# A change to a kernel

A Trainium2 kernel in raw Bass. Each change is traced through the code before it is run; then its result is given, and at the end why.

## The inputs

From the reference program:

~~~python
D_MODEL = 1024
BATCH = 1
SEQ = 256
DEPTH = 1
N_META = 16
NORM_EPS = 1e-6
HG_HEADS = 8
HG_DK = D_MODEL // HG_HEADS
HG_DV = D_MODEL // HG_HEADS
HG_WIDTH = HG_HEADS * HG_DK
HG_CHUNK = 16
MLA_HEADS = 8
QK_NOPE = 128
QK_ROPE = 64
V_HEAD = 128
Q_LORA = 256
KV_LORA = 256
ROPE_THETA = 10000.0
ATTN_BLOCK = 128
FFN_HIDDEN = ((8 * D_MODEL + 3 * 256 - 1) // (3 * 256)) * 256
IN_SIZES = (HG_WIDTH, HG_WIDTH, HG_WIDTH, HG_WIDTH,
            Q_LORA, KV_LORA, QK_ROPE,
            D_MODEL, D_MODEL)
IN_COLS = sum(IN_SIZES)
DEPTH_2 = 2
D_MIX = D_MODEL
D_CONV = D_MIX // 2
CONV_WIDTH = 31
N_HEADS = 8
HEAD_DIM = 64
D_ATTN = N_HEADS * HEAD_DIM
N_IDX_HEADS = 8
IDX_DIM = 64
TOPK_MAX = 256
Q_BLOCK = 64
POS_BLOCK = 128
LN_EPS = 1e-5
IDX_SCALE = IDX_DIM ** -0.5
IDX_W_SCALE = N_IDX_HEADS ** -0.5
DEEPNORM_ALPHA = (2.0 * DEPTH_2) ** 0.25
DEEPNORM_BETA = (8.0 * DEPTH_2) ** -0.25
D_IN = sum(IN_SIZES_2)
_drawn_inputs = setup_inputs
def setup_inputs(seed=0):
    out = dict(first_inputs(seed))
    for name, value in second_inputs(seed + 1).items():
        if name != "x":
            out[name + "_2"] = value
    return out
def setup_inputs(seed=0):
    import zlib
    import numpy as np
    out = dict(_drawn_inputs(seed))
    spreads = {}
    factors = {'b_gate': 6.228,
     'lb_logits': 2.87,
     'q_a_norm_g': 4.014,
     'kv_a_norm_g': 3.595,
     'ffn_post_g': 2.691,
     'conv_b_2': 8.0,
     'conv_ln_g_2': 8.0,
     'conv_ln_b_2': 8.0,
     'post_ln_g_2': 3.706,
     'post_ln_b_2': 4.009}
    for name, (base, spread) in spreads.items():
        noise = np.random.default_rng([zlib.crc32(name.encode()), seed]).standard_normal(out[name].shape)
        drawn = base * np.exp(spread * noise) if base else spread * noise
        out[name] = __import__('jax').numpy.asarray(drawn.astype(out[name].dtype))
    for name, factor in factors.items():
        out[name] = (out[name] * factor).astype(out[name].dtype)
    return out
~~~

## The kernel

This version passes the check below. Parts that the changes do not touch are left out, as marked.

~~~python
from contextlib import ExitStack
import numpy as np
import concourse.bass as bass
from concourse import mybir
F32 = mybir.dt.float32
F32R = mybir.dt.float32r
U32 = mybir.dt.uint32
ALU = mybir.AluOpType
ACT = mybir.ActivationFunctionType
P = 128
META = 16
SEQ = 256
L = META + SEQ
D = 1024
DC = D // P
HEADS = 8
EPS_RMS = 1e-6
EPS_LN = 1e-5
NEG = -3.0e38
BIG = 3.0e38
LORA = 256
NOPE, ROPE, VDIM = 128, 64, 128
MLA_SCALE = float(NOPE + ROPE) ** -0.5
FFN = 2816
FC = FFN // P
FFN_ITEMS = FFN // 256
LEVELS = 7
GATE_COL = 4 * D + 2 * LORA + ROPE
DEPTH2 = 2
CONV_C = 512
CC = CONV_C // P
TAPS = 31
HD = 64
TOPK = min(256, L // 4)
ROUNDS = -(-TOPK // 8)
IDX_SCALE = float(HD) ** -0.5
IDX_W_SCALE = float(HEADS) ** -0.5
ATT_SCALE = float(HD) ** -0.5
ALPHA = (2.0 * DEPTH2) ** 0.25
COL2 = dict(a=0, g=512, zc=1024, q=1536, k=2048, v=2560, za=3072, qi=3584, ki=4096)
KEY_CHUNKS = [(0, 128), (128, 128), (256, 16)]
CONST = {}
# ... lines 43 to 47 left out
N_CONST = _at
def shape_constants():
    c = np.zeros((P, N_CONST), np.float32)
    def put(name, a):
        at, n = CONST[name]
        c[:a.shape[0], at:at + n] = a
# ... lines 54 to 75 left out
VEC_LIST = [("mix_pre_g", 8), ("mix_post_g", 8), ("ffn_pre_g", 8), ("ffn_post_g", 8), ("b_gate", 16),
            ("lb_logits", 16), ("hg_norm_g", 1), ("q_a_norm_g", 2), ("kv_a_norm_g", 2),
            ("conv_b_2", 8), ("conv_ln_g_2", 8), ("conv_ln_b_2", 8), ("post_ln_g_2", 16), ("post_ln_b_2", 16)]
VEC = {}
# ... lines 80 to 83 left out
N_VEC = _at
TAP_COL = [N_VEC, N_VEC + TAPS * CC]
N_COLS = N_VEC + 2 * TAPS * CC
SLOTS = 3
ITEM_N = 2048
def items(name, n):
    return [(f"{name}{i}", 1) for i in range(n)]
STREAM = (items("c", 2) + [("kpe", 2)] + items("hg", 2) + items("wqb", 2) + items("wkvb", 2) + items("hg", 16)[2:]
# ... lines 92 to 97 left out
def pieces(item):
    if item.startswith("ffo"):
        return [(P, 0, 0, 6, P), (P, 6, 0, 5, P)]
    if item == "kpe":
        return [(2 * ROPE, 0, 0, DC, 2 * ROPE)]
    if item[2:] == "kw":
        return [(2 * HD + HEADS, 0, 0, DC, 2 * HD), (2 * HD + HEADS, 0, 2 * HD, DC, HEADS)]
    return [(2 * P, 0, 0, DC, P), (2 * P, 0, P, DC, P)]
PAIRS, PIECE_N = 4, DC * P
PIECES = [(n, m) for n, _ in STREAM if not n.startswith(("wqb", "wkvb")) for m in range(len(pieces(n)))]
SPLIT = {x: i for i, x in enumerate(PIECES)}
MLA_N = 2 * HEADS
DSA_N = [3 * HEADS, 2 * HEADS]
DSA_LAG = 2
CLN_STEP = [n - 4 for n in DSA_N]
def part(name, c):
    return f"{name}{c // 2}", c % 2
def ffi_chunk(j, up):
    return f"ffi{j // 2 * 2 + up}", j % 2
def z_chunks(l, s):
    n = DSA_N[l] + DSA_LAG + 1
    return [("zc" if z < 4 else "za", z % 4) for z in range(s * 8 // n, (s + 1) * 8 // n)]
ORDER = [("start", i) for i in range(12)]
# ... lines 121 to 138 left out
CHUNK = {c: i for i, c in enumerate(ORDER)}
SLOT, USE, PREV = {}, {}, {}
# ... lines 141 to 148 left out
ENDS = {g: SPLIT[x] for x, g in CHUNK.items() if x in SPLIT}
MLA_USED = dict(wqb0=("wqb", 9), wqb1=("wqb", 11), wkvb0=("wkvb", 12), wkvb1=("wkvb", 13))
def bass_blocks(nc, a, out):
    ctx = ExitStack()
    with ctx:
        def sb(name, shape, dt=F32):
            return ctx.enter_context(nc.sbuf_tensor(name, shape, dt))
        sems = {}
        def sem(name):
            if name not in sems:
                sems[name] = ctx.enter_context(nc.semaphore(name))
            return sems[name]
        ring = sb("ring", [P, SLOTS, ITEM_N])
        w_hi, w_lo = sb("w_hi", [P, PAIRS, PIECE_N], F32R), sb("w_lo", [P, PAIRS, PIECE_N], F32R)
        x_hi, x_lo = sb("x_hi", [P, DC, L], F32R), sb("x_lo", [P, DC, L], F32R)
        u_t = sb("u_t", [P, 4, L])
        const = sb("const", [P, N_CONST])
        MEANS = (D, LORA, P, CONV_C)
# ... lines 167 to 169 left out
        small = sb("small", [P, 64])
        hT = sb("hT", [P, DC, L])
        keep = sb("keep", [P, 2048])
        ZONE_A, ZONE_B = 10752, 13440
# ... lines 174 to 177 left out
        def in_zone(name, at, *shape):
            return nc.alloc_sbuf_tensor_at(name, [P, *shape], F32R, offset=zone_at + 4 * at)
        sq = sb("sq", [P, 2, L])
        nrm = sb("nrm", [P, 2, L])
        hg_rs = u_t[:, :, :].rearrange("p a b -> p (a b)")[:, 0:4 * SEQ].rearrange("p (a b) -> p a b", a=2)
        class Zone:
            def __init__(self, t, at=0):
                self.t, self.at = t, at
            def __call__(self, *shape):
                n = int(np.prod(shape))
                v = self.t[:, self.at:self.at + n]
                self.at += n
                if len(shape) == 2:
                    v = v.rearrange("p (a b) -> p a b", b=shape[1])
                if len(shape) == 3:
                    v = v.rearrange("p (a b c) -> p a b c", b=shape[1], c=shape[2])
                return v
        PS = ctx.enter_context(nc.psum_tensor("PS", [P, 8, 512], F32))
        def cst(name, rows=P):
            at, n = CONST[name]
            return const[0:rows, at:at + n]
        ident, rotm, cosT, sinT = cst("ident"), cst("rot"), cst("cos"), cst("sin")
        def vec(name, c):
            return cols[:, VEC[name] + c:VEC[name] + c + 1]
        eps_rms, eps_ln = small[:, 0:1], small[:, 1:2]
# ... lines 203 to 206 left out
        hg = z(HEADS, SEQ)
# ... lines 208 to 230 left out
        y_hg = Zone(zoneA, 3 * HEADS * L)(HEADS, SEQ)
        y_hi, y_lo = in_zone("y_hi", ZONE_A, DC, SEQ), in_zone("y_lo", ZONE_A + DC * SEQ, DC, SEQ)
# ... lines 233 to 248 left out
        szc, sza = z(CC, L), z(CC, L)
# ... lines 250 to 256 left out
        ycat = z(DC, L)
# ... lines 258 to 262 left out
        def slot(name):
            return ring[:, SLOT[name], :]
        def w_ready(eng, name):
            eng.wait_ge(sem(f"slot{SLOT[name]}_full"), USE[name])
        def piece_views(i):
            name, m = PIECES[i]
            width, row, col, rows, n = pieces(name)[m]
            src = slot(name)[:, row * width:(row + rows) * width].rearrange("p (k n) -> p k n", n=width)[:, :, col:col + n]
            return (src,) + tuple(w[:, i % PAIRS, 0:n * rows].rearrange("p (k n) -> p k n", n=n) for w in (w_hi, w_lo))
        def out_of_psum(eng, name, m=0):
            eng.wait_ge(sem("chunk_out"), CHUNK[name, m] + 1)
        def tap_weight(l, j, c):
            return cols[:, TAP_COL[l] + CC * j + c:TAP_COL[l] + CC * j + c + 1]
        Q_TILES = [(META, P, META + P), (META + P, P, L)]
        MLA_STEPS = [(h, *t) for h in range(HEADS) for t in Q_TILES]
        O_TILES = [[(0, META, META)] + Q_TILES, Q_TILES]
        TURN_BANKS = (6, 7, 2, 3)
        O_AT = {META: 0, META + P: 1, 0: 2}
        DSA_STEPS = [[(h, *t) for h in range(HEADS) for t in O_TILES[l]] for l in range(DEPTH2)]
        CAUSAL = {0: "causal_m", META: "causal_0", META + P: "causal_1"}
        block = ctx.enter_context(nc.Block())
        @block.sync
        def _(sp):
# ... lines 286 to 290 left out
            def free(name):
                before = PREV[name]
                if before in MLA_USED:
                    sp.wait_ge(sem("chunk_done"), CHUNK[MLA_USED[before]] + 1)
                elif before is not None:
                    sp.wait_ge(sem("w_lo"), SPLIT[before, len(pieces(before)) - 1] + 1)
            def full(name, ins):
                ins.then_inc(sem(f"slot{SLOT[name]}_full"), 16)
            def kview(w):
                return w.rearrange("(k p) n -> p k n", p=P)
            def load(name, w, n):
                k = w.shape[1]
                free(name)
                full(name, sp.dma_start(slot(name)[:, 0:k * n].rearrange("p (k n) -> p k n", k=k), w))
            w_in = kview(a["w_in"][0])
            def load_cols(name, w, count, c0=0, first=0):
                for i in range(first, count):
                    load(f"{name}{i}", w[:, :, c0 + i * 256:c0 + (i + 1) * 256], 256)
# ... lines 309 to 319 left out
            def load_twice(name, w, n, cols_):
                free(name)
                dst = slot(name)[:, 0:DC * (n + 64)].rearrange("p (k n) -> p k n", k=DC)
                full(name, sp.dma_start(dst[:, :, 0:64], w[:, :, cols_:cols_ + 64]))
                full(name, sp.dma_start(dst[:, :, 64:64 + n], w[:, :, cols_:cols_ + n]))
# ... lines 325 to 352 left out
        def _(pe):
            mm = nc.tensor.matmul
            def bank_free(g):
                if g >= 2:
                    pe.wait_ge(sem("chunk_out"), g - 1)
            def done(ins):
                ins.then_inc(sem("chunk_done"), 1)
            def linear(g, lhs, rhs, n, k=DC, rows=P, ready=None):
                bank_free(g)
                for i in range(k):
                    if ready:
                        ready(i)
                    last = mm(PS[0:rows, g % 2, 0:n], lhs(i), rhs(i), start=(i == 0), stop=(i == k - 1))
                done(last)
            def split_ready(i):
                pe.wait_ge(sem("w_lo"), i + 1)
            def three(out_, hi_w, lo_w, hi_x, lo_x, start, stop):
                mm(out_, hi_w, hi_x, start=start, stop=False)
                mm(out_, hi_w, lo_x, start=False, stop=False)
                return mm(out_, lo_w, hi_x, start=False, stop=stop)
            def chunk(name, m, x, t0=0, ready=None):
                g = CHUNK[name, m]
                split_ready(SPLIT[name, m])
# ... lines 376 to 385 left out
            def x_ready(tag):
                return lambda i: pe.wait_ge(sem(f"lo_{tag}"), i + 1)
            def mean_of(dim):
                return means[:, MEANS.index(dim), :]
            def norm_step(tag, c, count, bank, n, dim=D, first=0):
                pe.wait_ge(sem(f"sq_{tag}"), first + c + 1)
                mm(PS[:, bank, 0:n], mean_of(dim), sq[:, (first + c) % 2, 0:n], start=(c == 0),
                   stop=(c == count - 1)).then_inc(sem(f"sum_{tag}"), 1)
            def norm_sum(tag, count, bank, n, dim=D):
                for c in range(count):
                    norm_step(tag, c, count, bank, n, dim)
            def linear_norm(tag, chunks, n):
                for c, chunk in enumerate(chunks):
                    chunk()
                    if c:
                        norm_step(tag, c - 1, len(chunks), 2, n)
                norm_step(tag, len(chunks) - 1, len(chunks), 2, n)
            X = (x_hi, x_lo)
# ... lines 404 to 460 left out
            def rope(tag, i, src):
                if i >= 2:
                    pe.wait_ge(sem(f"{tag}_rope_out"), i - 1)
                mm(PS[:, 6 + i % 2, 0:src.shape[1]], rotm, src, start=True, stop=True)\
                    .then_inc(sem(f"{tag}_rope"), 1)
# ... lines 466 to 468 left out
            def attention_step(i, tag, steps, s_mm, o_mm, p_buf, pt_buf, probs, lag, o_banks):
                n = len(steps)
                if i < n:
                    if i >= 2:
                        pe.wait_ge(sem(f"{tag}_masked"), i - 1)
                    s_mm(steps[i], PS[:, 2 + i % 2, :]).then_inc(sem(f"{tag}_scores"), 1)
                j = i - lag
                if 0 <= j < n:
                    h, q0, nq, nk = steps[j]
                    pe.wait_ge(sem(f"{tag}_{probs}"), j + 1)
                    if j >= 2:
                        pe.wait_ge(sem(f"{tag}_pt_out"), j - 1)
                    for x, (k0, kn_) in enumerate(KEY_CHUNKS):
                        m = min(kn_, nk - k0)
                        if m > 0:
                            last = nc.tensor.transpose(PS[0:m, 4 + j % 2, x * P:x * P + nq],
                                                       p_buf[0:nq, j % (lag + 1), k0:k0 + m], ident[0:nq, 0:nq])
                    last.then_inc(sem(f"{tag}_pt"), 1)
                j = i - lag - 1
                if 0 <= j < n:
                    h, q0, nq, nk = steps[j]
                    pe.wait_ge(sem(f"{tag}_pt_out"), j + 1)
                    if j >= len(o_banks):
                        pe.wait_ge(sem(f"{tag}_o_out"), j + 1 - len(o_banks))
                    used = [(x, min(kn_, nk - k0)) for x, (k0, kn_) in enumerate(KEY_CHUNKS) if nk > k0]
                    for x, m in used:
                        last = o_mm(h, x, m, nq, PS[:, o_banks[j % len(o_banks)], :], pt_buf[0:m, j % 2, x * P:x * P + nq],
                                    dict(start=(x == 0), stop=(x == used[-1][0])))
                    last.then_inc(sem(f"{tag}_o"), 1)
            def mla_scores(step, b):
                h, q0, nq, nk = step
                r = slice(64 * (h % 2), 64 * (h % 2) + 64)
                mm(b[:, 0:nk], qn[:, h, q0 - META:q0 - META + nq], kn[:, h, 0:nk], start=True, stop=False)
                return mm(b[:, 0:nk], qpr[r, h // 2, q0 - META:q0 - META + nq], kpr[r, 0:nk], start=False, stop=True)
            def mla_out(h, x, m, nq, b, p_t, ends):
                return mm(b[:, 0:nq], vM[0:m, x, h * VDIM:(h + 1) * VDIM], p_t, **ends)
# ... lines 505 to 588 left out
            for l in range(DEPTH2):
                T = f"L{l}"
# ... lines 591 to 634 left out
                def dsa_scores(step, b):
                    h, q0, nq, nk = step
                    r = slice(64 * (h % 2), 64 * (h % 2) + 64)
                    return mm(b[0:nq, 0:nk], q2r[r, h // 2, q0:q0 + nq], k2r[r, h // 2, 0:nk], start=True, stop=True)
                def dsa_out(h, x, m, nq, b, p_t, ends):
                    return mm(b[0:nq, 0:HD], p_t, v2[0:m, x, h * HD:(h + 1) * HD], **ends)
                pe.wait_ge(sem("q_roped"), 8 * (l + 1))
                out_of_psum(pe, f"{T}vt", 2)
                for s in range(DSA_N[l] + DSA_LAG + 1):
                    attention_step(s, f"{T}att", DSA_STEPS[l], dsa_scores, dsa_out, at2_p, at2_pt, "exp", DSA_LAG, (6,))
                    if s == CLN_STEP[l]:
                        pe.wait_ge(sem(f"{T}tap"), CC * TAPS)
                        for c in range(CC):
                            last = mm(PS[:, 7, 0:n_q], mean_of(CONV_C), acc[:, c, q_from:L], start=(c == 0),
# ... lines 649 to 683 left out
        def _(pool):
            sub = nc.gpsimd.tensor_tensor
            def lo_items(first, last):
                for i in range(SPLIT[first, 0], SPLIT[last, len(pieces(last)) - 1] + 1):
                    src, hi_w, lo_w = piece_views(i)
                    if i < PAIRS:
                        pool.wait_ge(sem("first_w_hi"), i + 1)
                    else:
                        pool.wait_ge(sem("w_hi"), i - PAIRS + 1)
                    sub(lo_w, src, hi_w, ALU.subtract).then_inc(sem("w_lo"), 1)
            def lo_x(tag, c, dst, src, hi_):
                pool.wait_ge(sem(f"hi_{tag}"), c + 1)
                sub(dst, src, hi_, ALU.subtract).then_inc(sem(f"lo_{tag}"), 1)
            lo_items("c0", "c1")
            for c in range(DC):
# ... lines 699 to 721 left out
            for l in range(DEPTH2):
                T = f"L{l}"
# ... lines 724 to 731 left out
        def _(act):
            af = nc.scalar.activation
            def take(name, m, dst, f=ACT.Copy, rows=P, c0=0, n=L, view=None, count=True, **kw):
                g = CHUNK[name, m]
                act.wait_ge(sem("chunk_done"), g + 1)
                src = PS[0:rows, g % 2, c0:c0 + n]
                ins = af(dst, view(src) if view else src, f, **kw)
                if count:
                    ins.then_inc(sem("chunk_out"), 1)
                    if g in ENDS:
                        round_piece(ENDS[g] + PAIRS)
            def round_piece(i):
                if i < len(PIECES):
                    src, hi_w, _ = piece_views(i)
                    w_ready(act, PIECES[i][0])
                    af(hi_w, src, ACT.Copy).then_inc(sem("w_hi"), 1)
            def squares(tag, c, src, wait, n):
                wait()
                if c >= 2:
                    act.wait_ge(sem(f"sum_{tag}"), c - 1)
                af(sq[:, c % 2, 0:n], src, ACT.Square).then_inc(sem(f"sq_{tag}"), 1)
            def std(tag, sums, bank, eps, dst, guard=None):
                act.wait_ge(sem(f"sum_{tag}"), sums)
                act.wait_ge(sem("small"), 1)
                if guard:
                    act.wait_ge(*guard)
                af(dst, PS[:, bank, 0:dst.shape[1]], ACT.Sqrt, bias=eps).then_inc(sem(f"std_{tag}"), 1)
            for c in range(DC):
                take("start", c, hT[:, c, :])
# ... lines 761 to 764 left out
            for j, (at, n) in enumerate(((0, N_VEC), (TAP_COL[0], TAPS * CC), (TAP_COL[1], TAPS * CC))):
                take("start", DC + j, cols[:, at:at + n], n=n)
            take("start", DC + 3, vec_rows[:, 0, :], n=P)
            act.wait_ge(sem("lb_shift"), 2)
            af(lb_e0, lb_e0, ACT.Exp).then_inc(sem("lb_exp"), 1)
            af(lb_e1, lb_e1, ACT.Exp).then_inc(sem("lb_exp"), 1)
            for i in range(4):
                take(*part("c", i), c_raw[:, i, :])
            take("kpe", 0, kpe)
            for tag, first in (("cq", 0), ("ckv", 2)):
                for c in range(2):
                    def ready():
                        out_of_psum(act, *part("c", first + c))
                        if tag == "ckv":
                            act.wait_ge(sem("sum_cq"), 2)
# ... lines 780 to 790 left out
                    take("wkvb", HEADS + 2 * x + half, vM[0:n, x, half * 512:half * 512 + 512], rows=n, n=512)
            def attention_step(i, tag, steps, s_buf, p_buf, pt_buf, r_buf, o_of, lag, late):
                n = len(steps)
                if i < n:
                    h, q0, nq, nk = steps[i]
                    act.wait_ge(sem(f"{tag}_masked"), i + 1)
                    if i > lag:
                        act.wait_ge(sem(f"{tag}_pt"), i - lag)
                    af(p_buf[0:nq, i % (lag + 1), 0:nk], s_buf[0:nq, i % 2, 0:nk], ACT.Exp, scale=-1.0,
                       bias=r_buf[0:nq, i % 8, 0:1], accum_out=r_buf[0:nq, i % 8, 1:2])\
                        .then_inc(sem(f"{tag}_exp"), 1)
                j = i - lag
                if 0 <= j < n:
                    h, q0, nq, nk = steps[j]
                    act.wait_ge(sem(f"{tag}_pt"), j + 1)
                    if j >= 2:
                        act.wait_ge(sem(f"{tag}_o"), j - 1)
                    whole, rest = nk // P, nk % P
                    if whole:
                        v = pt_buf[:, j % 2, 0:whole * P].rearrange("p (x q) -> p x q", q=P)[:, :, 0:nq]
                        s = PS[:, 4 + j % 2, 0:whole * P].rearrange("p (x q) -> p x q", q=P)[:, :, 0:nq]
                        af(v, s, ACT.Copy)
                    af(pt_buf[0:rest, j % 2, whole * P:whole * P + nq],
                       PS[0:rest, 4 + j % 2, whole * P:whole * P + nq], ACT.Copy).then_inc(sem(f"{tag}_pt_out"), 1)
                j = i - lag - 1
                if 0 <= j < n:
                    h, q0, nq, nk = steps[j]
                    act.wait_ge(sem(f"{tag}_o"), j + 1)
                    dst = o_of(h, q0, nq)
                    if late:
                        act.wait_ge(sem(f"{tag}_inv"), j + 1)
                        af(dst, PS[0:nq, 6, 0:HD], ACT.Copy, scale=r_buf[0:nq, j % 8, 1:2])\
                            .then_inc(sem(f"{tag}_o_out"), 1)
                    else:
                        af(dst, PS[:, 6 + j % 2, 0:nq], ACT.Copy).then_inc(sem(f"{tag}_o_out"), 1)
                if i < n and not late:
                    h, q0, nq, nk = steps[i]
                    act.wait_ge(sem(f"{tag}_inv"), i + 1)
                    af(p_buf[0:nq, i % (lag + 1), 0:nk], p_buf[0:nq, i % (lag + 1), 0:nk], ACT.Copy,
                       scale=r_buf[0:nq, i % 8, 1:2]).then_inc(sem(f"{tag}_probs"), 1)
# ... lines 831 to 839 left out
            def take_gate(c):
                take(*part("gate", c), gates[:, c, :], ACT.Sigmoid, n=SEQ, bias=vec("b_gate", c))
# ... lines 842 to 851 left out
            for h in range(HEADS):
                act.wait_ge(sem("mla_o_out"), 2 * h + 2)
                af(x_hi[:, h, META:L], o_mla[:, h, :], ACT.Copy).then_inc(sem("hi_mla"), 1)
            for h in range(HEADS):
                take("kT", h, kT_tok[:, h, :], n=P, count=False)
# ... lines 857 to 859 left out
            for h in range(HEADS):
                take("S", h, S1[:, h, :], n=P, count=False)
                take("S", h, S2[:, h, :], c0=P, n=P)
            for h in range(HEADS):
                take("o", h, o_h[:, h, :], n=SEQ)
            for h in range(HEADS):
                squares("hg", h, o_h[:, h, :], lambda: out_of_psum(act, "o", h), SEQ)
                if h % 2:
                    std("hg", h + 1, 2 + h // 2, eps_rms, hg_rs[:, h // 2 % 2, :],
                        guard=(sem("y_hg"), h - 3) if h > 3 else (sem("lo_pre"), DC))
                    take(*part("mlo", 4 + h // 2), y_mla[:, 4 + h // 2, :], n=SEQ)
            act.wait_ge(sem("y_hg"), HEADS)
            for c in range(DC):
                take(*part("hgo", c), ya[:, c, :], n=SEQ)
            for c in range(DC):
# ... lines 875 to 877 left out
            for c in range(DC):
                def ready():
                    act.wait_ge(sem("h_mid"), c + 1)
                    act.wait_ge(sem("sum_post"), DC)
                squares("fpre", c, hT[:, c, META:L], ready, SEQ)
            std("fpre", DC, 3, eps_rms, nrm[:, 1, 0:SEQ])
            for j in range(FC):
                if j >= 4:
                    act.wait_ge(sem("lo_hid"), j - 3)
                take(*ffi_chunk(j, 0), hid[:, j % 4, :], ACT.Silu, n=SEQ)
                if j % 2:
                    for i in (j - 1, j):
                        if i >= 2:
                            act.wait_ge(sem("hi_hid"), i - 1)
                        take(*ffi_chunk(i, 1), up[:, i % 2, :], n=SEQ)
            for c in range(DC):
                for q in range(3):
                    act.wait_ge(sem("piece_done"), 3 * c + q + 1)
                    round_piece(SPLIT[f"ffo{2 * c + q // 2}", q % 2] + PAIRS)
                take("ffo", c, ffo[:, c, :], n=SEQ)
                round_piece(SPLIT[f"ffo{2 * c + 1}", 1] + PAIRS)
                squares("fpost", c, ffo[:, c, :], lambda: out_of_psum(act, "ffo", c), SEQ)
            std("fpost", DC, 2, eps_rms, nrm[:, 0, 0:SEQ])
            for l in range(DEPTH2):
                T = f"L{l}"
                q_from = 0 if l == 0 else META
                n_q = L - q_from
# ... lines 905 to 929 left out
                for s in range(DSA_N[l] + DSA_LAG + 1):
# ... lines 931 to 934 left out
                    if s == CLN_STEP[l] + 2:
                        for c in range(CC):
                            act.wait_ge(sem(f"{T}cln_centred"), c + 1)
                            af(cln_sq[:, c, 0:n_q], acc[:, c, q_from:L], ACT.Square).then_inc(sem(f"sq_{T}cln"), 1)
                    if s == CLN_STEP[l] + 4:
                        std(f"{T}cln", 1, 7, eps_ln, nrm[:, 0, 0:n_q])
                out_of_psum(act, *part(f"{T}za", 3))
                for g in (szc, sza):
                    af(g[:, :, q_from:L], g[:, :, q_from:L], ACT.Silu).then_inc(sem(f"{T}gates"), 1)
                for c in range(CC):
                    act.wait_ge(sem(f"{T}cln_scaled"), c + 1)
                    af(ycat[:, c, q_from:L], acc[:, c, q_from:L], ACT.Silu, scale=vec("conv_ln_g_2", 4 * l + c),
                       bias=vec("conv_ln_b_2", 4 * l + c)).then_inc(sem(f"{T}silu"), 1)
                for c in range(DC):
                    take(*part(f"{T}wo", c), zT[:, c, q_from:L], n=n_q)
                for c in range(DC):
                    squares(f"{T}pln", c, zT[:, c, q_from:L], lambda: act.wait_ge(sem(f"{T}pln_centred"), c + 1), n_q)
                std(f"{T}pln", DC, 5, eps_ln, nrm[:, 0, 0:n_q])
                for c in range(DC):
                    act.wait_ge(sem(f"{T}pln_scaled"), c + 1)
                    af(hT[:, c, q_from:L], zT[:, c, q_from:L], ACT.Identity, scale=vec("post_ln_g_2", 8 * l + c),
                       bias=vec("post_ln_b_2", 8 * l + c)).then_inc(sem("h_post"), 1)
            for t in range(2):
                for half in range(2):
                    take("out", 2 * t + half, out_tok[:, t, half * 512:half * 512 + 512], n=512)
        @block.vector
        def _(dve):
            v = nc.vector
            order = [0]
            def link(ins):
                order[0] += 1
                ins.then_inc(sem("dve_order"), 1)
                dve.wait_ge(sem("dve_order"), order[0])
            for i, dim in enumerate(MEANS):
                v.memset(means[:, i, :], 1.0 / dim).then_inc(sem("means"), 1)
            v.memset(small[:, 0:1], EPS_RMS)
            v.memset(small[:, 1:2], EPS_LN).then_inc(sem("small"), 1)
            for i in range(PAIRS):
                src, hi_w, _ = piece_views(i)
# ... lines 974 to 981 left out
            def rstd(tag, count, buf):
                dve.wait_ge(sem(f"std_{tag}"), count)
                link(v.reciprocal(buf, buf))
            def split(tag, dst, src):
                v.tensor_copy(dst, src).then_inc(sem(f"hi_{tag}"), 1)
            def norm_split(tag, name, src, rs, n, t0):
                for c in range(DC):
                    if c >= 4:
                        dve.wait_ge(sem(f"lo_{tag}"), c - 3)
                    link(v.scalar_tensor_tensor(out=u_t[:, c % 4, 0:n], in0=src(c), scalar=vec(name, c), in1=rs,
                                                op0=ALU.mult, op1=ALU.mult))
                    split(tag, x_hi[:, c, t0:t0 + n], u_t[:, c % 4, 0:n])
            rstd("pre", 1, nrm[:, 0, :])
            norm_split("pre", "mix_pre_g", lambda c: hT[:, c, :], nrm[:, 0, :], L, 0)
            dve.wait_ge(sem("lb_exp"), 2)
            link(v.tensor_tensor(lb_m, lb_e0, lb_e1, ALU.add))
            link(v.reciprocal(lb_m, lb_m))
            link(v.tensor_tensor(lb, lb_e0, lb_m, ALU.mult))
            link(v.tensor_scalar(oml, lb, -1.0, 1.0, ALU.mult, ALU.add))
            for tag, b, first, name in (("cq", 0, 0, "q_a_norm_g"), ("ckv", 1, 2, "kv_a_norm_g")):
                rstd(tag, 1, nrm[:, b, :])
                for c in range(2):
                    v.scalar_tensor_tensor(out=c_nrm[:, first + c, :], in0=c_raw[:, first + c, :],
                                           scalar=vec(name, c), in1=nrm[:, b, :],
                                           op0=ALU.mult, op1=ALU.mult).then_inc(sem("c_nrm"), 1)
            def rope(tag, i, src, dst, t0, n, ta, tb):
                v.tensor_tensor(ta[:, i % 2, 0:n], src, cosT[:, t0:t0 + n], ALU.mult)
                dve.wait_ge(sem(f"{tag}_rope"), i + 1)
                v.tensor_tensor(tb[:, i % 2, 0:n], PS[:, 6 + i % 2, 0:n], sinT[:, t0:t0 + n], ALU.mult)\
                    .then_inc(sem(f"{tag}_rope_out"), 1)
                dve.wait_ge(sem(f"{tag}_rope_out"), i + 1)
                v.tensor_tensor(dst, ta[:, i % 2, 0:n], tb[:, i % 2, 0:n], ALU.add).then_inc(sem(f"{tag}_roped"), 1)
            dve.wait_ge(sem("tables_in"), 16)
            out_of_psum(dve, "wqb", 11)
# ... lines 1016 to 1018 left out
            def attention_step(i, tag, steps, scale, mask_of, s_buf, r_buf, lag):
                if i < len(steps):
                    h, q0, nq, nk = steps[i]
                    dve.wait_ge(sem(f"{tag}_scores"), i + 1)
                    if i >= 2:
                        dve.wait_ge(sem(f"{tag}_exp"), i - 1)
                    v.tensor_tensor_reduce(out=s_buf[0:nq, i % 2, 0:nk], in0=PS[0:nq, 2 + i % 2, 0:nk],
                                           in1=mask_of(q0, nq, nk), scale=-scale, scalar=BIG,
                                           op0=ALU.add, op1=ALU.min,
                                           accum_out=r_buf[0:nq, i % 8, 0:1]).then_inc(sem(f"{tag}_masked"), 1)
                j = i - lag
                if 0 <= j < len(steps):
                    nq = steps[j][2]
                    dve.wait_ge(sem(f"{tag}_exp"), j + 1)
                    v.reciprocal(r_buf[0:nq, j % 8, 1:2], r_buf[0:nq, j % 8, 1:2]).then_inc(sem(f"{tag}_inv"), 1)
            def forget(h):
                out_of_psum(dve, *part("hg", HEADS + h))
                v.tensor_scalar(hf[:, h, :], hf[:, h, :], oml[:, h:h + 1], lb[:, h:h + 1], ALU.mult, ALU.add)\
                    .then_inc(sem("f_ready"), 1)
# ... lines 1038 to 1058 left out
            for lv in range(LEVELS + 1):
                for half in range(2):
                    for b in range(2):
# ... lines 1062 to 1066 left out
                        if lv == 0:
                            v.tensor_tensor(dst, src, m, ALU.mult).then_inc(sem("level_masked"), 1)
                        else:
                            v.copy_predicated(dst, m.bitcast(U32), src).then_inc(sem("level_masked"), 1)
                    hs = slice(4 * half, 4 * half + 4)
                    if lv == 0:
# ... lines 1073 to 1077 left out
                    B = 1 << (lv - 1)
# ... lines 1079 to 1100 left out
                    link(v.tensor_tensor(nxt, lo1, hi1, ALU.mult))
                    v.tensor_tensor(k_lo, k_lo, hi_, ALU.mult).then_inc(sem("level_ready"), 1)
            for h in range(HEADS):
                out_of_psum(dve, "S", h)
                v.scalar_tensor_tensor(out=S2[:, h, :], in0=S1[:, h, :], scalar=t128[:, h, 0:1], in1=S2[:, h, :],
                                       op0=ALU.mult, op1=ALU.add).then_inc(sem("state"), 1)
            def gate_mla(c):
                out_of_psum(dve, *part("mlo", c))
                v.tensor_tensor(y_mla[:, c, :], y_mla[:, c, :], gates[:, DC + c, :], ALU.mult)\
                    .then_inc(sem("b_gated"), 1)
            for c in range(4):
                gate_mla(c)
            dve.wait_ge(sem("chunk_done"), CHUNK["o", HEADS - 1] + 1)
            for h in range(HEADS):
                if h % 2 == 0:
                    rstd("hg", h // 2 + 1, hg_rs[:, h // 2 % 2, :])
                link(v.scalar_tensor_tensor(out=o_h[:, h, :], in0=o_h[:, h, :], scalar=vec("hg_norm_g", 0),
                                            in1=hg_rs[:, h // 2 % 2, h % 2 * SEQ:h % 2 * SEQ + SEQ], op0=ALU.mult, op1=ALU.mult))
                v.tensor_tensor(y_hg[:, h, :], o_h[:, h, :], hg[:, h, :], ALU.mult).then_inc(sem("y_hg"), 1)
                dve.wait_ge(sem("y_hg"), h + 1)
                split("hg", y_hi[:, h, :], y_hg[:, h, :])
            for c in range(4, DC):
                gate_mla(c)
            dve.wait_ge(sem("b_gated"), DC)
            dve.wait_ge(sem("chunk_done"), CHUNK["mlo3", 1] + 1)
            for c in range(DC):
                out_of_psum(dve, *part("hgo", c))
# ... lines 1128 to 1131 left out
            for c in range(DC):
                link(v.scalar_tensor_tensor(out=mixed[:, c, :], in0=mixed[:, c, :], scalar=vec("mix_post_g", c),
                                            in1=nrm[:, 0, 0:SEQ], op0=ALU.mult, op1=ALU.mult))
                v.tensor_tensor(hT[:, c, META:L], hT[:, c, META:L], mixed[:, c, :], ALU.add).then_inc(sem("h_mid"), 1)
            rstd("fpre", 1, nrm[:, 1, 0:SEQ])
            norm_split("fpre", "ffn_pre_g", lambda c: hT[:, c, META:L], nrm[:, 1, 0:SEQ], SEQ, META)
            for j in range(FC):
                out_of_psum(dve, *ffi_chunk(j, 1))
                link(v.tensor_tensor(hid[:, j % 4, :], hid[:, j % 4, :], up[:, j % 2, :], ALU.mult))
# ... lines 1141 to 1143 left out
            for c in range(DC):
                link(v.scalar_tensor_tensor(out=ffo[:, c, :], in0=ffo[:, c, :], scalar=vec("ffn_post_g", c),
                                            in1=nrm[:, 0, 0:SEQ], op0=ALU.mult, op1=ALU.mult))
                v.tensor_tensor(hT[:, c, META:L], hT[:, c, META:L], ffo[:, c, :], ALU.add).then_inc(sem("h_ready"), 1)
                dve.wait_ge(sem("h_ready"), c + 1)
                split("L0h", x_hi[:, c, :], hT[:, c, :])
            v.memset(upad[:, :, 0:TAPS - 1], 0.0)
            v.memset(top8[:, :, :], NEG)
            for l in range(DEPTH2):
                T = f"L{l}"
# ... lines 1154 to 1164 left out
                for s in range(16):
# ... lines 1166 to 1170 left out
                    v.scalar_tensor_tensor(out=score[:, t, 0:nk], in0=relu[:, s % 2, 0:nk], scalar=idx_w[:, t, h:h + 1],
                                           in1=cst(CAUSAL[q0]) if h == 0 else score[:, t, 0:nk],
                                           op0=ALU.mult, op1=ALU.add).then_inc(sem("score"), 1)
                dve.wait_ge(sem("score"), 16 * (l + 1))
                for r in range(ROUNDS):
                    for t in range(2):
                        nk = Q_TILES[t][2]
                        v.max(top8[:, t, :], score[:, t, 0:nk]).then_inc(sem("top"), 1)
                    for t in range(2):
                        nk = Q_TILES[t][2]
# ... lines 1181 to 1186 left out
                    if r >= ROUNDS - CC:
                        c = r - (ROUNDS - CC)
                        out_of_psum(dve, *part(f"{T}g", c))
                        v.tensor_tensor(upad[:, c, TAPS - 1:TAPS - 1 + L], upad[:, c, TAPS - 1:TAPS - 1 + L],
                                        gsig[:, c, :], ALU.mult).then_inc(sem(f"{T}gated"), 1)
                for t in range(2):
                    q0, nq, nk = Q_TILES[t]
                    link(v.tensor_scalar(sel[:, t, 0:nk], score[:, t, 0:nk], NEG, NEG, ALU.not_equal, ALU.mult))
                    link(v.tensor_tensor(sel[:, t, 0:nk], sel[:, t, 0:nk], cst(CAUSAL[q0]), ALU.min))
                def taps(first, last):
                    for j in range(first, last):
                        for c in range(CC):
                            w = tap_weight(l, j, c)
                            if j == 0:
                                ins = v.tensor_scalar(acc[:, c, :], upad[:, c, 0:L], w, vec("conv_b_2", 4 * l + c),
                                                      ALU.mult, ALU.add)
                            else:
                                dve.wait_ge(sem(f"{T}tap"), CC * (j - 1) + c + 1)
                                ins = v.scalar_tensor_tensor(out=acc[:, c, :], in0=upad[:, c, j:j + L], scalar=w,
                                                             in1=acc[:, c, :], op0=ALU.mult, op1=ALU.add)
                            ins.then_inc(sem(f"{T}tap"), 1)
                dve.wait_ge(sem(f"{T}gated"), CC)
                for i in range(8):
                    if i >= 4:
# ... lines 1211 to 1215 left out
                def centre(tag, count, src, bank_):
                    dve.wait_ge(sem(f"{tag}_mean"), 1)
                    for c in range(count):
                        v.tensor_tensor(src(c), src(c), PS[:, bank_, 0:n_all], ALU.subtract).then_inc(sem(f"{tag}_centred"), 1)
                def scale(tag, count, src):
                    rstd(tag, 1, nrm[:, 0, 0:n_all])
                    dve.wait_ge(sem(f"sq_{tag}"), count)
                    for c in range(count):
                        v.tensor_tensor(src(c), src(c), nrm[:, 0, 0:n_all], ALU.mult).then_inc(sem(f"{tag}_scaled"), 1)
                for s in range(CLN_STEP[l] + 6):
                    attention_step(s, f"{T}att", DSA_STEPS[l], ATT_SCALE,
                                   lambda q0, nq, nk: cst("causal_m")[0:nq, :] if q0 == 0
                                   else sel[:, (q0 - META) // P, 0:nk], at2_s, at2_r, 1)
# ... lines 1229 to 1232 left out
                        centre(f"{T}cln", CC, lambda c: acc[:, c, q_from:L], 7)
                    if s == CLN_STEP[l] + 5:
                        scale(f"{T}cln", CC, lambda c: acc[:, c, q_from:L])
                dve.wait_ge(sem("chunk_done"), CHUNK[f"{T}za1", 1] + 1)
                dve.wait_ge(sem(f"{T}gates"), 2)
                for c in range(CC):
                    dve.wait_ge(sem(f"{T}silu"), c + 1)
                    link(v.tensor_tensor(ycat[:, c, q_from:L], ycat[:, c, q_from:L], szc[:, c, q_from:L], ALU.mult))
                    split(f"{T}y", x_hi[:, c, q_from:L], ycat[:, c, q_from:L])
                for c in range(CC):
                    dve.wait_ge(sem(f"{T}o_turned"), c + 1)
                    v.tensor_tensor(ycat[:, CC + c, q_from:L], PS[:, TURN_BANKS[c], q_from:L], sza[:, c, q_from:L],
                                    ALU.mult).then_inc(sem(f"{T}o_gated"), 1)
                    dve.wait_ge(sem(f"{T}o_gated"), c + 1)
                    split(f"{T}y", x_hi[:, CC + c, q_from:L], ycat[:, CC + c, q_from:L])
                for c in range(DC):
                    out_of_psum(dve, *part(f"{T}wo", c))
                    v.scalar_tensor_tensor(out=zT[:, c, q_from:L], in0=hT[:, c, q_from:L], scalar=ALPHA,
# ... lines 1251 to 1255 left out
_INS = ["x", "meta_tokens", "w_in", "b_gate", "lb_logits", "hg_norm_g", "w_hg_o", "q_a_norm_g", "w_q_b",
# ... lines 1257 to 1259 left out
def kernel(**inputs):
# ... lines 1261 to 1266 left out
    for name in _INS + ["constants"]:
        arr = shape_constants() if name == "constants" else _np.ascontiguousarray(inputs[name])
        arrays[f"in_{name}"] = arr
        args[name] = nc.dram_tensor(f"in_{name}", arr.shape, _mybir.dt.from_np(arr.dtype), kind="ExternalInput").ap()
    out = nc.dram_tensor("out", (1, SEQ, D), F32, kind="ExternalOutput").ap()
# ... lines 1272 to 1275 left out
~~~

## The check

Each version is built for the chip and then run in the instruction-level simulator with its race detector on. The run must end, and the outputs must be finite and agree with the reference within bounds. A version can fail by a data race, a semaphore race, a deadlock, NaN or inf, wrong values, a read of memory that it has not written, or a refusal by the build. The simulator fills memory that was never written with NaN and refuses most reads of bytes that still belong to an earlier tile.

## Change 1, to the kernel above

~~~diff
--- before.py
+++ after.py
@@ -109,7 +109,7 @@
 MLA_N = 2 * HEADS
 DSA_N = [3 * HEADS, 2 * HEADS]
 DSA_LAG = 2
-CLN_STEP = [n - 4 for n in DSA_N]
+CLN_STEP = [DSA_N[0] - 6, DSA_N[1] - 4]
 def part(name, c):
     return f"{name}{c // 2}", c % 2
 def ffi_chunk(j, up):
@@ -745,6 +745,12 @@
                     src, hi_w, _ = piece_views(i)
                     w_ready(act, PIECES[i][0])
                     af(hi_w, src, ACT.Copy).then_inc(sem("w_hi"), 1)
+            def warm(f):
+                act.wait_ge(sem("small"), 1)
+                af(small[:, 4:5], small[:, 0:1], f)
+            def split(tag, c, dst, src, ready):
+                act.wait_ge(*ready)
+                af(dst, src, ACT.Copy).then_inc(sem(f"hi_{tag}"), 1)
             def squares(tag, c, src, wait, n):
                 wait()
                 if c >= 2:
@@ -765,9 +771,12 @@
             for j, (at, n) in enumerate(((0, N_VEC), (TAP_COL[0], TAPS * CC), (TAP_COL[1], TAPS * CC))):
                 take("start", DC + j, cols[:, at:at + n], n=n)
             take("start", DC + 3, vec_rows[:, 0, :], n=P)
+            for c in range(DC):
+                split("pre", c, x_hi[:, c, :], u_t[:, c % 4, :], (sem("u"), c + 1))
             act.wait_ge(sem("lb_shift"), 2)
             af(lb_e0, lb_e0, ACT.Exp).then_inc(sem("lb_exp"), 1)
             af(lb_e1, lb_e1, ACT.Exp).then_inc(sem("lb_exp"), 1)
+            warm(ACT.Sqrt)
             for i in range(4):
                 take(*part("c", i), c_raw[:, i, :])
             take("kpe", 0, kpe)
@@ -791,7 +800,7 @@
                     take("wkvb", HEADS + 2 * x + half, vM[0:n, x, half * 512:half * 512 + 512], rows=n, n=512)
             def attention_step(i, tag, steps, s_buf, p_buf, pt_buf, r_buf, o_of, lag, late):
                 n = len(steps)
-                if i < n:
+                def exp():
                     h, q0, nq, nk = steps[i]
                     act.wait_ge(sem(f"{tag}_masked"), i + 1)
                     if i > lag:
@@ -799,6 +808,8 @@
                     af(p_buf[0:nq, i % (lag + 1), 0:nk], s_buf[0:nq, i % 2, 0:nk], ACT.Exp, scale=-1.0,
                        bias=r_buf[0:nq, i % 8, 0:1], accum_out=r_buf[0:nq, i % 8, 1:2])\
                         .then_inc(sem(f"{tag}_exp"), 1)
+                if i < n and not late:
+                    exp()
                 j = i - lag
                 if 0 <= j < n:
                     h, q0, nq, nk = steps[j]
@@ -823,6 +834,8 @@
                             .then_inc(sem(f"{tag}_o_out"), 1)
                     else:
                         af(dst, PS[:, 6 + j % 2, 0:nq], ACT.Copy).then_inc(sem(f"{tag}_o_out"), 1)
+                if i < n and late:
+                    exp()
                 if i < n and not late:
                     h, q0, nq, nk = steps[i]
                     act.wait_ge(sem(f"{tag}_inv"), i + 1)
@@ -860,6 +873,7 @@
             for h in range(HEADS):
                 take("S", h, S1[:, h, :], n=P, count=False)
                 take("S", h, S2[:, h, :], c0=P, n=P)
+            warm(ACT.Sqrt)
             for h in range(HEADS):
                 take("o", h, o_h[:, h, :], n=SEQ)
             for h in range(HEADS):
@@ -868,7 +882,8 @@
                     std("hg", h + 1, 2 + h // 2, eps_rms, hg_rs[:, h // 2 % 2, :],
                         guard=(sem("y_hg"), h - 3) if h > 3 else (sem("lo_pre"), DC))
                     take(*part("mlo", 4 + h // 2), y_mla[:, 4 + h // 2, :], n=SEQ)
-            act.wait_ge(sem("y_hg"), HEADS)
+            for h in range(HEADS):
+                split("hg", h, y_hi[:, h, :], y_hg[:, h, :], (sem("y_hg"), h + 1))
             for c in range(DC):
                 take(*part("hgo", c), ya[:, c, :], n=SEQ)
             for c in range(DC):
@@ -881,6 +896,9 @@
                     act.wait_ge(sem("sum_post"), DC)
                 squares("fpre", c, hT[:, c, META:L], ready, SEQ)
             std("fpre", DC, 3, eps_rms, nrm[:, 1, 0:SEQ])
+            warm(ACT.Silu)
+            for c in range(DC):
+                split("fpre", c, x_hi[:, c, META:L], u_t[:, c % 4, 0:SEQ], (sem("u"), DC + c + 1))
             for j in range(FC):
                 if j >= 4:
                     act.wait_ge(sem("lo_hid"), j - 3)
@@ -890,6 +908,7 @@
                         if i >= 2:
                             act.wait_ge(sem("hi_hid"), i - 1)
                         take(*ffi_chunk(i, 1), up[:, i % 2, :], n=SEQ)
+            warm(ACT.Sqrt)
             for c in range(DC):
                 for q in range(3):
                     act.wait_ge(sem("piece_done"), 3 * c + q + 1)
@@ -898,6 +917,8 @@
                 round_piece(SPLIT[f"ffo{2 * c + 1}", 1] + PAIRS)
                 squares("fpost", c, ffo[:, c, :], lambda: out_of_psum(act, "ffo", c), SEQ)
             std("fpost", DC, 2, eps_rms, nrm[:, 0, 0:SEQ])
+            for c in range(DC):
+                split("L0h", c, x_hi[:, c, :], hT[:, c, :], (sem("h_ready"), c + 1))
             for l in range(DEPTH2):
                 T = f"L{l}"
                 q_from = 0 if l == 0 else META
@@ -945,6 +966,10 @@
                     act.wait_ge(sem(f"{T}cln_scaled"), c + 1)
                     af(ycat[:, c, q_from:L], acc[:, c, q_from:L], ACT.Silu, scale=vec("conv_ln_g_2", 4 * l + c),
                        bias=vec("conv_ln_b_2", 4 * l + c)).then_inc(sem(f"{T}silu"), 1)
+                act.wait_ge(sem("chunk_done"), CHUNK[f"{T}za1", 1] + 1)
+                for c in range(DC):
+                    split(f"{T}y", c, x_hi[:, c, q_from:L], ycat[:, c, q_from:L], (sem("y"), DC * l + c + 1))
+                warm(ACT.Sqrt)
                 for c in range(DC):
                     take(*part(f"{T}wo", c), zT[:, c, q_from:L], n=n_q)
                 for c in range(DC):
@@ -984,15 +1009,14 @@
                 link(v.reciprocal(buf, buf))
             def split(tag, dst, src):
                 v.tensor_copy(dst, src).then_inc(sem(f"hi_{tag}"), 1)
-            def norm_split(tag, name, src, rs, n, t0):
+            def norm(tag, name, src, rs, n):
                 for c in range(DC):
                     if c >= 4:
                         dve.wait_ge(sem(f"lo_{tag}"), c - 3)
-                    link(v.scalar_tensor_tensor(out=u_t[:, c % 4, 0:n], in0=src(c), scalar=vec(name, c), in1=rs,
-                                                op0=ALU.mult, op1=ALU.mult))
-                    split(tag, x_hi[:, c, t0:t0 + n], u_t[:, c % 4, 0:n])
+                    v.scalar_tensor_tensor(out=u_t[:, c % 4, 0:n], in0=src(c), scalar=vec(name, c), in1=rs,
+                                           op0=ALU.mult, op1=ALU.mult).then_inc(sem("u"), 1)
             rstd("pre", 1, nrm[:, 0, :])
-            norm_split("pre", "mix_pre_g", lambda c: hT[:, c, :], nrm[:, 0, :], L, 0)
+            norm("pre", "mix_pre_g", lambda c: hT[:, c, :], nrm[:, 0, :], L)
             dve.wait_ge(sem("lb_exp"), 2)
             link(v.tensor_tensor(lb_m, lb_e0, lb_e1, ALU.add))
             link(v.reciprocal(lb_m, lb_m))
@@ -1117,8 +1141,6 @@
                 link(v.scalar_tensor_tensor(out=o_h[:, h, :], in0=o_h[:, h, :], scalar=vec("hg_norm_g", 0),
                                             in1=hg_rs[:, h // 2 % 2, h % 2 * SEQ:h % 2 * SEQ + SEQ], op0=ALU.mult, op1=ALU.mult))
                 v.tensor_tensor(y_hg[:, h, :], o_h[:, h, :], hg[:, h, :], ALU.mult).then_inc(sem("y_hg"), 1)
-                dve.wait_ge(sem("y_hg"), h + 1)
-                split("hg", y_hi[:, h, :], y_hg[:, h, :])
             for c in range(4, DC):
                 gate_mla(c)
             dve.wait_ge(sem("b_gated"), DC)
@@ -1134,7 +1156,7 @@
                                             in1=nrm[:, 0, 0:SEQ], op0=ALU.mult, op1=ALU.mult))
                 v.tensor_tensor(hT[:, c, META:L], hT[:, c, META:L], mixed[:, c, :], ALU.add).then_inc(sem("h_mid"), 1)
             rstd("fpre", 1, nrm[:, 1, 0:SEQ])
-            norm_split("fpre", "ffn_pre_g", lambda c: hT[:, c, META:L], nrm[:, 1, 0:SEQ], SEQ, META)
+            norm("fpre", "ffn_pre_g", lambda c: hT[:, c, META:L], nrm[:, 1, 0:SEQ], SEQ)
             for j in range(FC):
                 out_of_psum(dve, *ffi_chunk(j, 1))
                 link(v.tensor_tensor(hid[:, j % 4, :], hid[:, j % 4, :], up[:, j % 2, :], ALU.mult))
@@ -1145,8 +1167,6 @@
                 link(v.scalar_tensor_tensor(out=ffo[:, c, :], in0=ffo[:, c, :], scalar=vec("ffn_post_g", c),
                                             in1=nrm[:, 0, 0:SEQ], op0=ALU.mult, op1=ALU.mult))
                 v.tensor_tensor(hT[:, c, META:L], hT[:, c, META:L], ffo[:, c, :], ALU.add).then_inc(sem("h_ready"), 1)
-                dve.wait_ge(sem("h_ready"), c + 1)
-                split("L0h", x_hi[:, c, :], hT[:, c, :])
             v.memset(upad[:, :, 0:TAPS - 1], 0.0)
             v.memset(top8[:, :, :], NEG)
             for l in range(DEPTH2):
@@ -1233,18 +1253,15 @@
                         centre(f"{T}cln", CC, lambda c: acc[:, c, q_from:L], 7)
                     if s == CLN_STEP[l] + 5:
                         scale(f"{T}cln", CC, lambda c: acc[:, c, q_from:L])
-                dve.wait_ge(sem("chunk_done"), CHUNK[f"{T}za1", 1] + 1)
                 dve.wait_ge(sem(f"{T}gates"), 2)
                 for c in range(CC):
                     dve.wait_ge(sem(f"{T}silu"), c + 1)
-                    link(v.tensor_tensor(ycat[:, c, q_from:L], ycat[:, c, q_from:L], szc[:, c, q_from:L], ALU.mult))
-                    split(f"{T}y", x_hi[:, c, q_from:L], ycat[:, c, q_from:L])
+                    v.tensor_tensor(ycat[:, c, q_from:L], ycat[:, c, q_from:L], szc[:, c, q_from:L], ALU.mult)\
+                        .then_inc(sem("y"), 1)
                 for c in range(CC):
                     dve.wait_ge(sem(f"{T}o_turned"), c + 1)
                     v.tensor_tensor(ycat[:, CC + c, q_from:L], PS[:, TURN_BANKS[c], q_from:L], sza[:, c, q_from:L],
-                                    ALU.mult).then_inc(sem(f"{T}o_gated"), 1)
-                    dve.wait_ge(sem(f"{T}o_gated"), c + 1)
-                    split(f"{T}y", x_hi[:, CC + c, q_from:L], ycat[:, CC + c, q_from:L])
+                                    ALU.mult).then_inc(sem("y"), 1)
                 for c in range(DC):
                     out_of_psum(dve, *part(f"{T}wo", c))
                     v.scalar_tensor_tensor(out=zT[:, c, q_from:L], in0=hT[:, c, q_from:L], scalar=ALPHA,
~~~

### Trace

**1. Hunks in order.**
- `CLN_STEP` becomes `[18, 12]`; it was `[20, 12]`, since `DSA_N = [24, 16]`. It is used in the PE, ACT and DVE loops.
- ACT gains `warm(f)`, which reads `small[:, 0:1]` and writes `small[:, 4:5]`, and a `split` that copies to x_hi or y_hi and increments `hi_{tag}`.
- ACT takes over the hi copies for `pre`, `hg`, `fpre`, `L0h` and `{T}y`. They wait on `u`, `y_hg`, `h_ready` and `y`.
- In ACT `attention_step`, the Exp moves to the end of the step when `late`.
- DVE `norm_split` becomes `norm`, which increments `u` and no longer links or copies.
- DVE loses the `y_hg` and `h_ready` self-waits with their copies, the `za1` wait, the link on ycat, and `{T}o_gated`. It now increments `y`.

**2. `warm`.** Can it read unwritten bytes? It waits `small` >= 1, which the second memset increments; the first memset is earlier on the same in-order engine. `small` is an SBUF tensor of 64 columns, so column 4 is in range. Whether another view covers column 4 lies in lines left out.

**3. `u` and `u_t`.** `norm("pre")` raises `u` from 0 to 8 and `norm("fpre")` from 8 to 16. ACT waits c+1 and `DC + c + 1`.
- Could slot c % 4 be overwritten under ACT's read? At c = 4, DVE waits `lo_pre` >= 1. Pool raises that only after `pool.wait_ge(sem(f"hi_{tag}"), c + 1)`, and ACT's copy raises `hi_pre`. The read at c = 0 is therefore finished. At c = 7 the wait is `lo_pre` >= 4, in the same way.
- Could ACT's early position stall it? The pool's `lo_items("c0", "c1")` covers pieces 0 to 3, all with `i < PAIRS`. They need only `first_w_hi`, not an ACT rounding, so that path is open.

**4. The `hg` copy.** ACT now writes y_hi after all `take("o", h)`, each of which waits `chunk_done`. For these y_hi writes that takes the place of the DVE wait on chunk `("o", 7)`, which stays in DVE. Each copy waits `y_hg` >= h+1, which is ordered after earlier DVE use of the zone. The copies now follow the `mlo` takes, so the pool must split the mlo weights before `lo_x("hg", ...)`. That order is in lines left out.

**5. `L0h`.** `h_ready` counts 1 to 8, and ACT waits c+1 after `std("fpost")`. The later DVE read of hT for zT waits on a `wo` chunk, which depends on data derived through PE, pool and ACT from that hT. The removed self-wait is covered by that chain.

**6. `y`.** Layer 0 raises it to 8 and layer 1 to 16; ACT waits `DC * l + c + 1`. DVE's removed `za1` wait is covered by `gates` >= 2, because ACT raises gates after `out_of_psum(act, *part(f"{T}za", 3))`, and that is the same chunk. ACT also waits `chunk_done` itself before writing x_hi. `o_gated` had only the DVE self-wait among the printed lines.

**7. The late Exp.** With lag 2, take ACT step 10.
- pt_out for j = 8 needs `pt` >= 9. The transpose needs `exp` >= 9, and exp 8 was issued at the end of ACT step 8.
- The output for j = 7 needs `o` >= 8 and `inv` >= 8. The DVE reciprocal for j = 7 runs in DVE step 8, after `exp` >= 8.
- exp(10) needs `masked` >= 11. DVE step 10 needs scores 11 and `exp` >= 9, both reachable. PE's score matmul for step 10 comes before its transposes in that step.

The reordering alone makes no cycle.

**8. `CLN_STEP[0]` = 18 on DVE.** Does anything besides the norm depend on it? The DVE loop is `for s in range(CLN_STEP[l] + 6)`, which the diff does not touch, and it calls `attention_step(..., at2_s, at2_r, 1)`, so lag = 1.
- Before: range(26), s = 0..25.
- After, layer 0: range(24), s = 0..23.
- Layer 1: range(18) with n = 16, s = 0..17, unchanged.

First trip, s = 0: masked 0, j = -1, no reciprocal. Middle trip, s = 12: masked 12, reciprocal j = 11. Last trip, s = 23: masked 23 brings `L0att_masked` to 24, and the reciprocal for j = 22 brings `L0att_inv` to 23. The reciprocal for j = 23 needs s = 24, which no longer exists. The old loop ran it at s = 24, with one spare trip.

**9. Who needs `L0att_inv` = 24?** The ACT loop is `for s in range(DSA_N[l] + DSA_LAG + 1)`, s = 0..26. Its third part uses j = i - lag - 1; at s = 26, j = 23. It does `act.wait_ge(sem(f"{tag}_inv"), j + 1)`, which is `inv` >= 24, when `late`.

Is `late` true here? The ACT call is left out. However, the late branch reads `PS[0:nq, 6, 0:HD]`, which fits `dsa_out` writing `b[0:nq, 0:HD]` with `o_banks` `(6,)`. The other branch reads banks 6 and 7 over all partitions, which fits `mla_out`. PE's DSA call also waits on `"exp"`, whereas the non-late branch increments `probs`. So DSA is late.

**10. Could a later line supply the increment?** After the loop, DVE waits `dve.wait_ge(sem(f"{T}gates"), 2)`. ACT raises `L0gates` only after its own loop ends, and ACT is held at s = 26. The printed lines after the DVE loop contain no reciprocal on `at2_r`. The name `{T}att` carries the layer, so layer 1 could not fill the count either. Lines 1229 to 1232 inside the DVE loop are left out; the printed lines around them place the `centre` call there.

ACT therefore waits for `L0att_inv` 24, DVE waits for `L0gates` 2, and neither moves. PE and pool then starve before the layer 0 output projection.

**11. Remaining `CLN_STEP` uses.** PE takes the convolution mean at s = 18 after `L0tap` >= 124, and DVE scales at s = 23, its last trip, so the norm itself still completes. ACT's steps 20 and 22 lie inside its 27 trips. Only the reciprocal count is short.

**12. Weighing.** The moved copies keep their ordering where printed, and their open points rest on lines left out. The short DVE loop is certain on every schedule: 23 increments against a wait for 24, with the only onward path blocked behind it. Earlier phases should run without fault, so the forecast is a hang in layer 0's attention tail.

Verdict before the run: it deadlocks (chance of passing: 4 in 100).

### Result

The version deadlocked.

~~~text
DeadlockException: Deadlock detected!
simulate(): machine quiescent with 51 timeline(s) still parked — deadlock:
  core 0 I-10175: parked on SemWait { wait: SyncWait { sync_type: semaphore, id: 222, ant_name: Some("L0att_inv"), wait_mode: sem_ge_imm, wait_value: Some(24), wait_reg: None }, receive_overhead_ns: 8 }
  core 0 I-11907: parked on SemWait { wait: SyncWait { sync_type: semaphore, id: 225, ant_name: Some("L0gates"), wait_mode: sem_ge_imm, wait_value: Some(2), wait_reg: None }, receive_overhead_ns: 11 }
  core 0 I-281: parked on SemWait { wait: SyncWait { sync_type: semaphore, id: 107, ant_name: Some("w_lo"), wait_mode: sem_ge_imm, wait_value: Some(191), wait_reg: None }, receive_overhead_ns: 0 }
[cut]
~~~

## Trying a fix

Steps 8 to 10 found it. `L0att_inv` stops at 23 because the DVE loop has only 24 trips, so ACT's wait for 24 never passes; the `L0gates` wait for 2 is DVE's, behind it. The trip count has to cover both the norm and `DSA_N[l] + 1` attention trips.

~~~diff
--- before.py
+++ after.py
@@ -1243,5 +1243,5 @@
                     for c in range(count):
                         v.tensor_tensor(src(c), src(c), nrm[:, 0, 0:n_all], ALU.mult).then_inc(sem(f"{tag}_scaled"), 1)
-                for s in range(CLN_STEP[l] + 6):
+                for s in range(max(CLN_STEP[l] + 6, DSA_N[l] + 1)):
                     attention_step(s, f"{T}att", DSA_STEPS[l], ATT_SCALE,
                                    lambda q0, nq, nk: cst("causal_m")[0:nq, :] if q0 == 0
~~~

Layer 0 now makes max(24, 25) = 25 trips, and s = 24 runs only the reciprocal for j = 23, which needs `exp` 24 from ACT step 23. Layer 1 keeps max(18, 17) = 18. `CLN_STEP[0]` stays 18, and the scale at s = 23 needs the std of ACT step 22. The remaining risk is a second fault behind the hang: the moved `y` copies or `warm` may meet an overlap in left-out lines. A pass is likelier than not. Chance of passing: 80 in 100.

The patched version passed the check.

The run confirms that one more DVE trip in layer 0 ends the hang and that the check finds no second fault behind it; the patched version was not run on a chip. It cures the fault and keeps `CLN_STEP[0]` at 18; in the printed lines, the one wait it adds is the extra trip's wait for `L0att_exp` 24, which the last reciprocal needs. "runs only the reciprocal" leans on left-out lines 1229 to 1232, which share the loop body. A reciprocal placed after the loop and before the `L0gates` wait, with the same wait on `L0att_exp` and the same increment of `L0att_inv`, would also serve.

## Why change 1 failed

The deciding rule is arithmetic in the code: DVE calls `attention_step` with lag 1, so its loop needs at least `DSA_N[l] + 1` trips. Before the change, `CLN_STEP[0] + 6` gave 26 trips where 25 were needed, one to spare.

A chip would hang too (not run): the Trainium skill's page "Debugging Trainium Hangs" names an unsatisfiable semaphore wait as a usual cause of a hang.

The trace in hindsight. The trace's forecast was right, and by the real cause. Step 8 decided it by recounting the DVE trips and the last reciprocal; steps 9 and 10 paired that count with the waits on ACT and DVE. Step 9 inferred `late` for the left-out ACT call from the printed branches, and the parked wait on `L0att_inv` fits it. Step 10 counted on no reciprocal in the left-out lines 1229 to 1232, which the message also bears out. The doubts in steps 2 and 4, about column 4 of `small` and the pool's order around the `hg` copy, rested on left-out lines; the patched version keeps both and passed, so the check finds no fault there.

To carry over. When a change moves a step constant that also sets a loop's length, recount that loop's trips against the step count plus lag of everything else it carries, and compare the last increment with the last wait on the other engine.
